# A change to a kernel

A Trainium2 kernel in raw Bass. Each change is traced through the code before it is run; then its result is given, and at the end why.

## The inputs

From the reference program:

~~~python
D_MODEL = 1024
BATCH = 1
SEQ = 1024
DEPTH = 2
DEC_BATCH = 8
DEC_SEQ = 8
PAST_LEN = 256
PAGE_SIZE = 128
N_A_LAYERS = DEPTH // 2
N_B_LAYERS = DEPTH - N_A_LAYERS
D_FF = 4 * D_MODEL
EPS = 1e-6
A_HEADS = 8
A_DK = D_MODEL // A_HEADS
A_DV = D_MODEL // A_HEADS
A_QK_W = A_HEADS * A_DK
A_V_W = A_HEADS * A_DV
A_CONV = 4
A_CHUNK = 64
A_CONV_W = 2 * A_QK_W + A_V_W
A_IN_W = A_CONV_W + A_V_W + 2 * A_HEADS
B_HEADS = 8
B_HD = D_MODEL // (2 * B_HEADS)
B_QK_W = B_HEADS * 2 * B_HD
B_V_W = B_HEADS * 2 * B_HD
ROPE_THETA = 500000.0
ROT_DIM = B_HD // 4
Q_BLOCK = 128
kernel_name = "yoco_gdn_diffattn_step"
~~~

The reference program's inputs, by name, type and shape:

~~~text
x_prompt: float32 [1, 1024, 1024]
x_sample: float32 [8, 8, 1024]
cache_k: float32 [20, 128, 8, 2, 64]
cache_v: float32 [20, 128, 8, 128]
page_table: int32 [8, 2]
state_delta: float32 [1, 8, 8, 128, 128]
state_conv: float32 [1, 8, 3, 3072]
ln_mix: float32 [2, 1024]
ln_mlp: float32 [2, 1024]
w_up: float32 [2, 1024, 4096]
w_down: float32 [2, 4096, 1024]
w_in_a: float32 [1, 1024, 4112]
conv_a: float32 [1, 4, 3072]
a_log: float32 [1, 8]
dt_bias: float32 [1, 8]
o_norm_a: float32 [1, 128]
w_out_a: float32 [1, 1024, 1024]
ln_kv: float32 [1024]
w_kv: float32 [1024, 2048]
k_norm: float32 [64]
w_q_b: float32 [1, 1024, 1024]
q_norm_b: float32 [1, 64]
lam_q1: float32 [1, 64]
lam_k1: float32 [1, 64]
lam_q2: float32 [1, 64]
lam_k2: float32 [1, 64]
subln_b: float32 [1, 128]
w_out_b: float32 [1, 1024, 1024]
~~~

## The kernel

This version passes the check below. Parts that the changes do not touch are left out, as marked.

~~~python
import math
import numpy as np
import concourse.bass as bass
from concourse import mybir
F32 = mybir.dt.float32
F32R = mybir.dt.float32r
BF16 = mybir.dt.bfloat16
I32 = mybir.dt.int32
ALU = mybir.AluOpType
ACT = mybir.ActivationFunctionType
AX = mybir.AxisListType
ds = bass.ds
P = 128
D = 1024
KC = D // P
SEQ = 1024
NB, NQ = 8, 8
NS = NB * NQ
T = SEQ + NS
GRP = 364
TP = 3 * GRP
WIDTH = [GRP, GRP, T - 2 * GRP]
H = 8
# ... lines 24 to 26 left out
TAPS = 4
CONVW = 3 * D
U = SEQ // P + 1
UW = U * P
NG = 3
GW = 3 * P
LV = 7
HB = P // 2
B_HD = 64
# ... lines 36 to 41 left out
NEG = -1e30
def causal_mask():
    j, i = np.arange(P)[:, None], np.arange(P)[None, :]
    prompt = (i >= j).astype(np.float32)
    sample = ((i >= j) & (i // NQ == j // NQ)).astype(np.float32)
    return np.stack([prompt, prompt, prompt, sample], 1)
def level_masks():
    j, i = (np.arange(P) % HB)[:, None], np.arange(HB)[None, :]
    out = []
    for l in range(LV - 1):
        b = 1 << l
        out.append(-((i // (2 * b) == j // (2 * b)) & (i % (2 * b) >= b) & (j % (2 * b) < b)).astype(np.float32))
    out.append((i == j).astype(np.float32))
    return np.stack(out, 1)
# ... lines 56 to 67 left out
        self.sem, self.per = nc.alloc_semaphore(name), per
    def at(self, i, k=None):
        v = i * self.per + (self.per if k is None else k)
        return max(v, 0) if isinstance(v, int) else v
class Slab:
    def __init__(self, n0, per=0, j=0):
        self.args = (n0, per, j)
        self.slot = n0 % 2
        self.n = n0 + per * j
        self.half = n0 // 2 + (per // 2) * j
# ... lines 78 to 80 left out
def program(nc, x_prompt, x_sample, cache_k, cache_v, page_table, state_delta, state_conv,
# ... lines 82 to 87 left out
    class Region:
        def __init__(self, at):
            self.at = at
        def tensor(self, name, shape, dt=F32):
            size = int(np.prod(shape[1:])) * (2 if dt == BF16 else 4)
            t = nc.alloc_sbuf_tensor_at(name, shape, dt, offset=base + self.at)
            self.at += (size + 31) // 32 * 32
            assert self.at <= top, (name, self.at, top)
            return t
    mem = Region(0)
# ... lines 98 to 101 left out
    RAW = [mem.tensor(f"w_raw{s}", [P, KC, P]) for s in range(2)]
# ... lines 103 to 105 left out
    IDENT = mem.tensor("ident", [P, P])
    ONES = mem.tensor("ones", [P, P])
    PAR = mem.tensor("params", [P, 44])
    cw_at = mem.at
    CW = mem.tensor("conv_w", [P, TAPS, 3, H])
    LAM = mem.tensor("lam", [P, 2])
# ... lines 112 to 115 left out
    PS = nc.alloc_psum_tensor("ps", [P, 8, 512], F32)
# ... lines 117 to 121 left out
    def load_slab(sp, s, src, wide=False):
        dst = RAW[s.slot][:, :, :]
        if wide:
            dst = dst.rearrange("p (k a) c -> p k (a c)", a=2)
        sp.wait_ge(w_lo.sem, w_lo.at(s.n - 2))
        sp.dma_start(dst, src).then_inc(w_dma[s.slot], 16)
# ... lines 128 to 134 left out
    def hi_slab(act, s):
        act.wait_ge(w_scaled.sem, w_scaled.at(s.n))
        act.wait_ge(w_used.sem, w_used.at(s.n - 2))
        nc.scalar.activation(WH[s.slot][:, :, :], RAW[s.slot][:, :, :], ACT.Copy).then_inc(w_hi.sem, 1)
    def lo_slab(dve, s):
        dve.wait_ge(w_hi.sem, w_hi.at(s.n))
        nc.vector.tensor_tensor(WL[s.slot][:, :, :], RAW[s.slot][:, :, :], WH[s.slot][:, :, :].bitcast(F32),
                                ALU.subtract).then_inc(w_lo.sem, 1)
    def slab_products(s, bank, xh, xl, ks, chunks, cols=None, first=True, last=True):
# ... lines 144 to 156 left out
    block_stack = block_cm.__enter__()
    mem = Region(work_at)
# ... lines 159 to 165 stand in the diff
    SSC = mem.tensor("sum_sq_token", [P, U])
    DIAG = [mem.tensor(f"diag{i}", [P, P]) for i in range(2)]
    SQ0 = mem.tensor("sq_token", [P, D])
    keep = Region(top - 12288)
    INC = keep.tensor("inc", [P, 4, P])
    LMASK = keep.tensor("level_masks", [P, LV, HB])
    BM = keep.tensor("batch_mask", [NS, NB])
    SCT = keep.tensor("state_conv_t", [P, 3, H, NB, TAPS - 1])
    HSA = keep.tensor("head_scalars_all", [P, H, 6, U])
    HS = keep.tensor("head_scalars", [P, 6, U])
    E8A = keep.tensor("sample_decay_all", [P, H, NB])
    E8 = keep.tensor("sample_decay", [P, NB])
    CWH = keep.tensor("conv_w_head", [P, TAPS, 3])
    TAIL = keep.tensor("conv_tail", [P, 3, 27])
    TAILT = keep.tensor("conv_tail_t", [27, 3, P])
    c_in = nc.alloc_semaphore("constants_in")
    r_in = nc.alloc_semaphore("rows_in")
    x_in = [nc.alloc_semaphore(f"x_in{i}") for i in range(4)]
    s_tr = Steps(nc, "start_transposed")
    s_cp = Steps(nc, "start_copied")
    t_tr = Steps(nc, "xy_transposed")
    t_hi = Steps(nc, "x_hi_and_y_copied_by_scalar")
    t_lo = Steps(nc, "x_lo_and_y_copied_by_vector")
    t_ss = Steps(nc, "x_sum_sq")
    t_dg = Steps(nc, "x_diag")
    t_bc = Steps(nc, "x_sum_bcast")
    l_dv = Steps(nc, "lam_vector")
# ... lines 193 to 236 stand in the diff
                mm = nc.tensor.transpose(PS[:, b + k // 4, (k % 4) * P:(k % 4) * P + w],
                                         XIN[t % 4][0:w, k * P:(k + 1) * P], IDENT[0:w, 0:w])
# ... lines 239 to 257 stand in the diff
        nc.tensor.matmul(PS[:, t // 4, (t % 4) * P:(t % 4) * P + w], ONES[0:w, :], DIAG[t % 2][0:w, 0:w],
                         start=True, stop=True).then_inc(t_bc.sem, 1)
    def exp_ln_set():
        nc.scalar.preload_act_table_set("natural_log_exp_and_others")
    def start_scalar(act):
# ... lines 263 to 269 stand in the diff
            nc.scalar.activation(SQ0[0:w, :], XIN[t % 4][0:w, :], ACT.Square,
                                 accum_out=SSC[0:w, t:t + 1]).then_inc(t_ss.sem, 1)
            act.wait_ge(t_tr.sem, t_tr.at(t))
            b = 4 + 2 * (t % 2)
            for half in range(2):
# ... lines 275 to 299 stand in the diff
            dve.wait_ge(t_bc.sem, t_bc.at(t - 2))
            nc.vector.tensor_scalar(DIAG[t % 2][0:w, 0:w], IDENT[0:w, 0:w], SSC[0:w, t:t + 1], None,
                                    ALU.mult).then_inc(t_dg.sem, 1)
            dve.wait_ge(t_hi.sem, t_hi.at(t))
            b = 4 + 2 * (t % 2)
            for half in range(2):
                c = (slice(None), slice(4 * half, 4 * half + 4), slice(t * P, t * P + w))
# ... lines 307 to 313 stand in the diff
        dve.wait_ge(l_ac.sem, l_ac.at(0))
        nc.vector.tensor_tensor(LSC[:, 6:7], LSC[:, 3:4], LSC[:, 2:3], ALU.subtract).then_inc(l_dv.sem, 1)
# ... lines 316 to 321 stand in the diff
    QKV = [mem.tensor(f"{n}_t", [P, UW]) for n in "qkv"]
    ZS = mem.tensor("z_silu", [P, TP])
    QD = mem.tensor("q_decayed", [P, UW])
    a_lt = mem.at
    LT = mem.tensor("lower_t", [P, U, HB])
    LX = mem.tensor("lower_cross_t", [HB, U, HB])
    a_at = mem.at
# ... lines 329 to 332 left out
    UI = mem.tensor("inverse_t", [P, U, P])
    a_y = mem.at
    YY = mem.tensor("half_product", [P, U, HB])
    mem.at = a_y + UW * 4
    ATT = mem.tensor("attn_t", [P, U, P])
    a_k = mem.at
    KB = mem.tensor("k_scaled", [P, U, P])
    KD = mem.tensor("k_decayed", [P, U, P])
# ... lines 341 to 346 left out
    assert mem.at <= top - 12288, (mem.at, top - 12288)
    SB8 = Region(a_lt).tensor("state_sample", [P, NB, P])
    SQ = Region(a_at).tensor("squares", [P, TP])
    WT = Region(a_t).tensor("w_t", [P, U, P])
    DT = Region(a_u).tensor("decay_t", [P, UW])
# ... lines 352 to 358 stand in the diff
    BAF = mem.tensor("ba_features", [P, TP])
    BA = mem.tensor("ba", [P, U, 16])
    GT = [mem.tensor(f"gate{i}", [P, H, U]) for i in range(4)]
    ADT = mem.tensor("a_log_dt", [P, 2, H])
# ... lines 363 to 427 stand in the diff
        act.wait_ge(g_act.sem, g_act.at(2))
        nc.scalar.activation(GT[2][:, :, :], GT[2][:, :, :], ACT.Exp, scale=-1.0).then_inc(g_act.sem, 1)
# ... lines 430 to 436 stand in the diff
        nc.scalar.activation(HSA[:, :, 5, :], PS[:, 6, 0:U * H].rearrange("p (u h) -> p h u", h=H),
# ... lines 438 to 463 stand in the diff
        dve.wait_ge(g_act.sem, g_act.at(5))
        step(nc.vector.tensor_scalar(GT[0][:, :, :], GT[0][:, :, :], 1.0, None, ALU.add))
        step(nc.vector.reciprocal(HSA[:, :, 1, :], GT[0][:, :, :]))
        step(nc.vector.scalar_tensor_tensor(GT[2][:, :, :], GT[1][:, :, :], 0.0, GT[2][:, :, :], ALU.max, ALU.add))
        step(nc.vector.tensor_tensor(GT[2][:, :, :], GT[2][:, :, :],
                                     ADT[:, 0, :].unsqueeze(2).to_broadcast([P, H, U]), ALU.mult))
        step(nc.vector.tensor_scalar(HSA[:, :, 0, :], GT[2][:, :, :], -1.0, None, ALU.mult))
        nc.vector.memset(HSA[NS:P, :, 0, U - 1:U], 0.0)
# ... lines 472 to 490 stand in the diff
    a_cv = Steps(nc, "conv_taps", TAPS)
# ... lines 492 to 543 left out
    def b3(bank, n=3):
# ... lines 545 to 553 left out
    TI, UC = TU[:, 0], TU[:, 1]
# ... lines 555 to 557 left out
    def load_in(sp, g, s):
        load_slab(sp, in_slab(g, s), w_in_a[0, :, ds(s * D + g * P, P)].rearrange("(k p) c -> p k c", p=P))
# ... lines 560 to 564 left out
    def next_head_loads(sp, g):
        if isinstance(g, int) and g == H - 1:
            proj_a.first_loads(sp)
        else:
# ... lines 569 to 575 stand in the diff
        tails_out(sp, 0)
    def delta_sync(sp, h, g):
        if g is not None:
            load_in(sp, g, 2)
# ... lines 580 to 583 left out
        if g is not None:
            load_in(sp, g, 3)
# ... lines 586 to 673 left out
    def delta_levels_tensor(pe, h):
        def half(r):
            L, G = r // 3 + 1, r % 3
# ... lines 677 to 695 left out
        def join(r):
            L, G = r // 3 + 1, r % 3
# ... lines 698 to 758 left out
    def scan_sample_u(pe, h):
        pe.wait_ge(d_uc.sem, d_uc.at(h, U - 1))
        pe.wait_ge(d_si, 16 * h + 16)
        last = U - 1
# ... lines 763 to 766 left out
        mm = nc.tensor.matmul(PS[:, 3, 0:NS], VB[:, last, :], UI[:, last, 0:NS], start=False, stop=True,
                              skip_group_check=True)
        mm.then_inc(d_pu.sem, 1)
    def scan_sample_o(pe, h):
        last = U - 1
        pe.wait_ge(d_uc.sem, d_uc.at(h, U))
        pe.wait_ge(d_oc.sem, d_oc.at(h, U - 1))
        nc.tensor.transpose(PS[:, 4, 0:P], U8T[:, :], IDENT[:, :]).then_inc(d_pu.sem, 1)
# ... lines 775 to 779 left out
        mm = nc.tensor.matmul(PS[:, 3, 0:NS], U8[:, :], ATT[0:NS, last, 0:NS], start=False, stop=True,
                              skip_group_check=True)
        mm.then_inc(d_po.sem, 1)
    def scan_sample_state(pe, h):
        last = U - 1
# ... lines 785 to 790 left out
    def first_products(pe, n):
        for b in range(3):
            pe.wait_ge(a_ev.sem, a_ev.at(n.n, b + 1) - 4)
            for t, (w, x) in enumerate(((WH, XH), (WH, XL), (WL, XH))):
                nc.tensor.matmul(PS[:, b, 0:GRP], w[n.slot][:, 0, :], x[:, 0, b * GRP:(b + 1) * GRP],
                                 start=t == 0, stop=False)
    def delta_first_window_tensor(pe):
        for s in range(4):
            n = in_slab(0, s)
            pe.wait_ge(w_lo.sem, w_lo.at(n.n))
# ... lines 801 to 806 stand in the diff
                    tail_tensor(pe, 0)
# ... lines 808 to 881 left out
    def delta_main_scalar(act, h, slab):
        act.wait_ge(d_pu.sem, d_pu.at(h, 0))
        for G in range(NG):
            act.wait_ge(d_df.sem, d_df.at(h, G + 1))
            for x in range(3):
                u = 3 * G + x
                ins = nc.scalar.activation(DB[:, cols(u)], DT[:, cols(u)], ACT.Exp, bias=HS[:, 0, u:u + 1])
# ... lines 889 to 895 left out
        for G in range(NG):
# ... lines 897 to 901 left out
            for x in range(3):
                u = 3 * G + x
                ins = nc.scalar.activation(KD[:, u, :], PS[:, G, cols(x)], ACT.Copy, scale=HS[:, 4, u:u + 1])
            ins.then_inc(d_vk.sem, 1)
        for r in range(NR):
            L, G = r // 3 + 1, r % 3
# ... lines 908 to 915 left out
            rows = slice(0, P) if L < LV - 1 else half_rows(1)
            nc.scalar.activation(gc(YY, G, n)[rows], PS[rows, G, 0:n * HB], ACT.Copy).then_inc(d_yc.sem, 1)
            if L == LV - 1:
                for v in range(2):
                    q = half_rows(v)
                    ins = nc.scalar.activation(g3(UI, G)[q, :, hcols(v)], UC[q, 3 * G:3 * G + 3, :], ACT.Copy)
                ins.then_inc(d_dc.sem, 1)
        for G in range(NG):
            act.wait_ge(d_pw.sem, d_pw.at(h, G + 1))
            act.wait_ge(d_py.sem, d_py.at(h))
            nc.scalar.activation(g3(WT, G), b3(G), ACT.Copy, scale=-1.0).then_inc(d_wc.sem, 1)
    def u_scalar(act, h, t):
# ... lines 928 to 932 left out
        nc.scalar.activation(UU[t % 2][:, :], PS[:, 3, 0:P], ACT.Copy, scale=HS[:, 1, t:t + 1]).then_inc(d_uc.sem, 1)
    def sample_u_t_scalar(act, h):
        act.wait_ge(d_pu.sem, d_pu.at(h, U))
        nc.scalar.activation(U8T[:, :], PS[:, 3, 0:P], ACT.Copy).then_inc(d_uc.sem, 1)
    def sample_u_scalar(act, h):
        act.wait_ge(d_pu.sem, d_pu.at(h))
        nc.scalar.activation(U8[:, :], PS[0:NS, 4, 0:P], ACT.Copy, scale=HS[0:NS, 1, U - 1:U]).then_inc(d_uc.sem, 1)
    def o_scalar(act, h, t):
# ... lines 941 to 943 left out
        w = tile_width(t)
# ... lines 945 to 951 stand in the diff
                exp_ln_set()
            elif s == 2:
                act.wait_ge(a_si.sem, a_si.at(0, 1))
                norm_square(act, q_sq, QKV[0][:, 0:TP])
# ... lines 956 to 1030 left out
    def delta_main_vector(dve, h, slab):
        dve.wait_ge(d_pu.sem, d_pu.at(h, 0))
        def differences(G):
            dve.wait_ge(d_pg.sem, d_pg.at(h, G + 1))
            for x in range(3):
                u = 3 * G + x
                ins = nc.vector.tensor_scalar(DT[:, cols(u)], PS[:, G, cols(x)], HS[:, 2, u:u + 1], 0.0,
# ... lines 1038 to 1065 left out
        for r in range(NR):
            L, G = r // 3 + 1, r % 3
# ... lines 1068 to 1112 left out
    def conv_tap(dve, h, g, s, w):
        i = 3 * g + s
        if w == 0:
            dve.wait_ge(a_ev.sem, a_ev.at(4 * g + s))
            if s == 0 and h is not None:
                dve.wait_ge(d_kk.sem, d_kk.at(h))
                dve.wait_ge(d_tk.sem, d_tk.at(h))
        else:
            dve.wait_ge(a_cv.sem, a_cv.at(i, w))
        for out, src in ((QKV[s][:, 0:SEQ], RP[s % 2][:, w:w + SEQ]),
                         (QKV[s][:, SEQ:T].rearrange("p (b q) -> p b q", b=NB), RS[s % 2][:, :, w:w + NQ])):
            if w == 0:
                ins = nc.vector.tensor_scalar(out, src, CWH[:, w, s:s + 1], None, ALU.mult)
            else:
                ins = nc.vector.scalar_tensor_tensor(out, src, CWH[:, w, s:s + 1], out, ALU.mult, ALU.add)
        ins.then_inc(a_cv.sem, 1)
    def evacuate(dve, g, s):
        n = in_slab(g, s).n
        if s == 3:
            dve.wait_ge(o_mu.sem, o_mu.at(g - 1, 1))
            dve.wait_ge(w_used.sem, w_used.at(n))
            for b in range(3):
                c = slice(b * GRP, (b + 1) * GRP)
                nc.vector.tensor_tensor(ZS[:, c], PS[:, b, 0:GRP], RSTD[:, c], ALU.mult).then_inc(a_ev.sem, 1 + b // 2)
            return
        p, q = RP[s % 2], RS[s % 2]
        o = TAPS - 1
        if s == 2:
            dve.wait_ge(a_cv.sem, a_cv.at(3 * g))
        else:
            dve.wait_ge(a_cv.sem, a_cv.at(3 * g - 1))
        nc.vector.tensor_copy(q[:, :, 0:o], SCT[:, s, ds(g, 1), :, :].rearrange("p a b w -> p (a b) w"))
        dve.wait_ge(w_used.sem, w_used.at(n))
        for b in range(2):
            nc.vector.tensor_tensor(p[:, o + b * GRP:o + (b + 1) * GRP], PS[:, b, 0:GRP], RSTD[:, b * GRP:(b + 1) * GRP],
                                    ALU.mult).then_inc(a_ev.sem, 1)
        r = SEQ - 2 * GRP
        nc.vector.tensor_tensor(p[:, o + 2 * GRP:o + SEQ], PS[:, 2, 0:r], RSTD[:, 2 * GRP:SEQ], ALU.mult)
        nc.vector.tensor_tensor(q[:, :, o:o + NQ], PS[:, 2, r:r + NS].rearrange("p (b q) -> p b q", b=NB),
                                RSTD[:, SEQ:T].rearrange("p (b q) -> p b q", b=NB), ALU.mult).then_inc(a_ev.sem, 1)
        dve.wait_ge(a_ev.sem, a_ev.at(n, 3))
        nc.vector.tensor_copy(TAIL[:, s, 0:o], p[:, SEQ:SEQ + o])
        nc.vector.tensor_copy(TAIL[:, s, o:o + NB * o].rearrange("p (b w) -> p b w", b=NB),
                              q[:, :, NQ:NQ + o]).then_inc(a_ev.sem, 1)
    def evacuate_q(dve, g, b):
# ... lines 1158 to 1160 left out
        bank = NEXT_BANK[b]
# ... lines 1162 to 1172 left out
        nc.vector.tensor_tensor(q[:, :, o:o + NQ], PS[:, bank, r:r + NS].rearrange("p (b q) -> p b q", b=NB),
                                RSTD[:, SEQ:T].rearrange("p (b q) -> p b q", b=NB), ALU.mult).then_inc(a_ev.sem, 1)
# ... lines 1175 to 1177 left out
        nc.vector.tensor_copy(TAIL[:, 0, o:o + NB * o].rearrange("p (b w) -> p b w", b=NB),
                              q[:, :, NQ:NQ + o]).then_inc(a_ev.sem, 1)
    def qk_normed(dve, g, s):
        dve.wait_ge(q_ln.sem, q_ln.at(2 * g + s))
        src = QKV[s][:, 0:TP]
        nc.vector.scalar_tensor_tensor(src, src, DH ** -0.5 if s == 0 else 1.0, RN[:, :], ALU.mult,
                                       ALU.mult).then_inc(q_mu.sem, 1)
    def conv_weights(dve, g):
        dve.wait_ge(a_cv.sem, a_cv.at(3 * g - 1))
        nc.vector.tensor_copy(CWH[:, :, :], CW[:, :, :, ds(g, 1)].rearrange("p w s a -> p w (s a)")).then_inc(a_cw.sem, 1)
        dve.wait_ge(a_cw.sem, a_cw.at(g))
    def head_scalars(dve, g):
        nc.vector.tensor_scalar(E8[:, :], E8A[:, ds(g, 1), :].rearrange("p a b -> p (a b)"), 1.0, None, ALU.mult)
# ... lines 1191 to 1205 stand in the diff
                head_scalars(dve, 0)
            evacuate(dve, 0, s)
        qk_normed(dve, 0, 1)
    def gate_o(dve, h, step):
        o = MIX[:, ds(h, 1), :].rearrange("p a c -> p (a c)")
        if step == 0:
# ... lines 1212 to 1253 left out
    def delta_main_gpsimd(pool, h):
        pool.wait_ge(d_pu.sem, d_pu.at(h, 0))
        for L in range(LV - 1):
            for G in range(NG):
# ... lines 1258 to 1269 left out
                if L == 3:
                    m = 0 if G < 2 else 1
                    nc.gpsimd.tensor_tensor(g3(ATT, G), g3(ATT, G), INC[:, m:m + 3, :], ALU.mult).then_inc(d_am.sem, 1)
                nc.gpsimd.tensor_tensor(AT[:, L % 3, 3 * G:3 * G + n, :], g3(LT, G, n),
                                        LMASK[:, L:L + 1, :].to_broadcast([P, n, HB]), ALU.mult).then_inc(d_at.sem, 1)
# ... lines 1275 to 1284 left out
    def delta_window_gpsimd(pool, h, g):
# ... lines 1286 to 1291 left out
        nc.gpsimd.tensor_tensor(UZ[:, :, :], U8[:, :].unsqueeze(1).to_broadcast([NS, NB, P]),
                                BM[:, :].unsqueeze(2).to_broadcast([NS, NB, P]), ALU.mult).then_inc(d_uz.sem, 1)
        pool.wait_ge(d_po.sem, d_po.at(h))
        pool.wait_ge(d_si, 16 * h + 16)
        nc.gpsimd.tensor_tensor(SB8[:, :, :], SB8[:, :, :], bc(E8[:, :]), ALU.mult).then_inc(d_uz.sem, 1)
    def over_delta_heads(eng, body):
# ... lines 1298 to 1304 stand in the diff
        over_delta_heads(sp, body)
# ... lines 1306 to 1311 stand in the diff
            delta_levels_tensor(pe, h)
            delta_window_tensor(pe, h, h + 1)
# ... lines 1314 to 1317 left out
    def delta_all_scalar(act):
        hi_slab(act, Slab(0))
# ... lines 1320 to 1324 left out
        over_delta_heads(act, body)
        delta_main_scalar(act, H - 1, None)
# ... lines 1327 to 1332 stand in the diff
            dve.wait_ge(q_mu.sem, q_mu.at(2 * h + 1))
            delta_main_vector(dve, h, in_slab(h + 1, 1))
            delta_window_vector(dve, h, h + 1)
        over_delta_heads(dve, body)
# ... lines 1337 to 1345 stand in the diff
            scale_slab(pool, in_slab(h + 1, 1), G_MIX0)
            delta_main_gpsimd(pool, h)
# ... lines 1348 to 1351 left out
    mem = Region(mix_at)
    OL = mem.tensor("mix_lo", [P, H, TP], F32R)
    mem = Region(mix_at)
    HID0 = [mem.tensor(f"hidden0_{n}", [P, 4, TP], F32R) for n in ("hi", "lo")]
    mem = Region(work_at)
# ... lines 1357 to 1362 left out
    mem = Region(work_at)
# ... lines 1364 to 1393 left out
        def tensor(self, pe):
            def body(j):
                for s in range(2):
                    n = self.slab(j, s)
                    pe.wait_ge(w_lo.sem, w_lo.at(n.n))
                    pe.wait_ge(self.free.sem, self.free.at(2 * j + s - 2))
                    for k in range(KC):
                        if j == 0 and s == 0:
                            pe.wait_ge(self.lo.sem, self.lo.at(k))
                        mm = slab_products(n, 3 * s, OH, OL, [k], KC)
                    mm.then_inc(w_used.sem, 1)
            for j in range(KC // 2):
                body(j)
# ... lines 1407 to 1513 left out
        def tensor(self, pe):
            def body(part, kind, g, par, s, n, o, op, u, up, d, after):
                first = part == "head" and s == 0
                pe.wait_ge(w_lo.sem, w_lo.at(n.n))
                if kind == "up":
                    pe.wait_ge(self.free.sem, self.free.at(o - 2))
                    for k in range(KC):
                        if first:
                            self.before.x_ready(pe, k)
                        mm = slab_products(n, 3 * op, XH, XL, [k], KC)
                    mm.then_inc(w_used.sem, 1)
                    if first:
                        pe.wait_ge(self.before.sums.sem, self.before.sums.at(KC - 1))
                        for c in range(3):
                            if c == 2:
                                pe.wait_ge(self.rs.sem, self.rs.at(0, 1))
                            nc.tensor.matmul(PS[:, 6 + c % 2, 0:WIDTH[c]], ONES[:, :], SQA[:, c * GRP:c * GRP + WIDTH[c]],
                                             start=True, stop=True).then_inc(self.ss.sem, 1)
                    return
                if s == 0:
                    pe.wait_ge(self.lo.sem, self.lo.at(4 * g + 3))
                for a in range(2):
                    pe.wait_ge(self.free.sem, self.free.at(o + a - 2))
                    mm = slab_products(n, 3 * ((op + a) % 2), HID[par][0], HID[par][1], range(4), 4,
                                       cols=slice(a * P, (a + 1) * P))
                    mm.then_inc(self.half.sem if a == 0 else w_used.sem, 1)
            self.run(pe, body)
# ... lines 1541 to 1627 left out
    mem = Region(work_at)
# ... lines 1629 to 1633 left out
    KS = [KS0, KS1]
# ... lines 1635 to 1642 left out
    PT = [mem.tensor(f"probs_t{i}", [P, SEQ // P, P]) for i in range(2)]
# ... lines 1644 to 1663 left out
    VR = MIX[:, H - 1, :]
# ... lines 1665 to 1711 left out
    def att_load(sp, j, a, s):
        src = w_q_b[0] if s == 1 else w_kv
# ... lines 1714 to 1726 left out
    def att_sync(sp):
# ... lines 1728 to 1733 left out
        for n, full in enumerate((np.eye(P), np.where(k > q, NEG, 0.0))):
            for part in range(2):
                rows = full[part * B_HD:(part + 1) * B_HD]
# ... lines 1737 to 1739 left out
        for dst, a, name in ((COS[:, :], tables[:, 0], "c_cos"), (SIN[:, :], tables[:, 1], "c_sin"),
                             (BO64[:, :], np.kron(np.eye(2), np.ones((B_HD, B_HD))), "c_map_ones"),
                             (STK[:, :], np.concatenate([np.eye(NS)] * 2), "c_stack"),
                             (MASKF[:, :], mask, "c_masks")):
# ... lines 1744 to 1748 left out
        def key_pages(h, before=None):
            head = ds(h, 1)
            for n in range(NB * NPG):
                src = cache_k[pages[n], :, head, :, :].rearrange("a t b m d -> (a t b) (m d)")
# ... lines 1753 to 1768 left out
        def body(j, a):
            h = 2 * j + a
            last = is_head(j, a, H - 1)
# ... lines 1772 to 1774 left out
            for n in range(NB * NPG):
                src = cache_v[pages[n], :, head, :].rearrange("a t b d -> (a t b) d")
# ... lines 1777 to 1879 left out
        mm = nc.tensor.matmul(PS[:, 6, SUMS:SUMS + w], ONES[:, :], SQO[p % 2][:, 0:w], start=True, stop=i == NT)
# ... lines 1881 to 2307 left out
        for step in range(3):
# ... lines 2309 to 2312 left out
        for step in range(3):
# ... lines 2314 to 2538 left out
~~~

## The check

Each version is built for the chip and then run in the instruction-level simulator with its race detector on. The run must end, and the outputs must be finite and agree with the reference within bounds. A version can fail by a data race, a semaphore race, a deadlock, NaN or inf, wrong values, a read of memory that it has not written, or a refusal by the build. The simulator fills memory that was never written with NaN and refuses most reads of bytes that still belong to an earlier tile.

## Change 1, to the kernel above

~~~diff
--- before.py
+++ after.py
@@ -159,7 +159,7 @@
     XIN = [mem.tensor(f"x_in{i}", [P, D]) for i in range(4)]
     PROWS = mem.tensor("param_rows", [44, P])
     CROWS = mem.tensor("conv_rows", [TAPS * 3 * H, P])
-    SROWS = mem.tensor("state_conv_rows", [NB * (TAPS - 1), CONVW])
+    SROWS = mem.tensor("state_conv_rows", [4 * NB * (TAPS - 1), CONVW // 4])
     LROW = mem.tensor("lam_row", [1, 2, 2, B_HD])
     LPROD = mem.tensor("lam_prod", [1, 2, B_HD])
     LSC = mem.tensor("lam_scalars", [1, 8])
@@ -193,44 +193,63 @@
     l_ac = Steps(nc, "lam_scalar")
     n_ln = Steps(nc, "rstd_steps")
     pads = Steps(nc, "pads_set")
-    N_CONST, N_ROWS = 5, 17
+    N_CONST, N_ROWS = 16, 9
     def tile_width(t):
         return P if t < SEQ // P else NS
+    def x_rows_in(sp, t):
+        if t >= 4:
+            sp.wait_ge(t_tr.sem, t_tr.at(t - 4))
+            sp.wait_ge(t_ss.sem, t_ss.at(t - 4))
+        w = tile_width(t)
+        src = x_prompt[0, t * P:(t + 1) * P, :] if t < U - 1 else x_sample.rearrange("b q d -> (b q) d")
+        sp.dma_start(XIN[t % 4][0:w, :], src).then_inc(x_in[t % 4], 16)
+    def x_in_at(t):
+        return 16 * (t // 4 + 1) + (16 if t % 4 == 0 else 0)
     def start_sync(sp):
-        def const(dst, a, name):
-            sp.dma_start(dst, nc.inline_tensor(np.ascontiguousarray(a), name).ap()).then_inc(c_in, 16)
-        const(IDENT[:, :], np.eye(P, dtype=np.float32), "c_ident")
-        xs = x_sample.rearrange("b q d -> (b q) d")
-        for t in range(U):
-            if t == 4:
-                const(ONES[:, :], np.ones((P, P), np.float32), "c_ones")
-                rows = [(0, ln_mix[0]), (8, ln_mix[1]), (16, ln_mlp[0]), (24, ln_mlp[1]), (32, ln_kv)]
-                for r, v in rows:
-                    sp.dma_start(PROWS[r:r + KC, :], v.rearrange("(k c) -> k c", c=P)).then_inc(r_in, 16)
-                sp.dma_start(PROWS[40:41, :], o_norm_a).then_inc(r_in, 16)
-                sp.dma_start(PROWS[41:42, :], subln_b).then_inc(r_in, 16)
-                for m in range(2):
-                    c = slice(m * B_HD, (m + 1) * B_HD)
-                    sp.dma_start(PROWS[42:43, c], k_norm.rearrange("(a c) -> a c", a=1)).then_inc(r_in, 16)
-                    sp.dma_start(PROWS[43:44, c], q_norm_b).then_inc(r_in, 16)
-                sp.dma_start(CROWS[:, :], conv_a[0].rearrange("w (r c) -> (w r) c", c=P)).then_inc(r_in, 16)
-                sp.dma_start(SROWS[:, :], state_conv[0].rearrange("b w c -> (b w) c")).then_inc(r_in, 16)
-                for n, v in enumerate((lam_q1, lam_k1, lam_q2, lam_k2)):
-                    sp.dma_start(LROW[:, n // 2, n % 2, :], v).then_inc(r_in, 16)
-                const(INC[:, :, :], causal_mask(), "c_inc")
-                const(LMASK[:, :, :], level_masks(), "c_levels")
-                const(BM[:, :], np.repeat(np.eye(NB, dtype=np.float32), NQ, 0), "c_batch")
-            if t >= 4:
-                sp.wait_ge(t_tr.sem, t_tr.at(t - 4))
-                sp.wait_ge(t_ss.sem, t_ss.at(t - 4))
-            w = tile_width(t)
-            src = x_prompt[0, t * P:(t + 1) * P, :] if t < U - 1 else xs
-            sp.dma_start(XIN[t % 4][0:w, :], src).then_inc(x_in[t % 4], 16)
+        def inline(dst, a, name):
+            return sp.dma_start(dst, nc.inline_tensor(np.ascontiguousarray(a.astype(np.float32)), name).ap())
+        inline(IDENT[:, :], np.eye(P), "c_ident").then_inc(x_in[0], 16)
+        x_rows_in(sp, 0)
+        x_rows_in(sp, 1)
+        for r, v in ((0, ln_mix), (16, ln_mlp)):
+            sp.dma_start(PROWS[r:r + 16, :], v.rearrange("l (k c) -> (l k) c", c=P)).then_inc(r_in, 16)
+        sp.dma_start(PROWS[32:40, :], ln_kv.rearrange("(k c) -> k c", c=P)).then_inc(r_in, 16)
+        sp.dma_start(PROWS[40:41, :], o_norm_a).then_inc(r_in, 16)
+        sp.dma_start(PROWS[41:42, :], subln_b).then_inc(r_in, 16)
+        for m in range(2):
+            c = slice(m * B_HD, (m + 1) * B_HD)
+            sp.dma_start(PROWS[42:43, c], k_norm.rearrange("(a c) -> a c", a=1)).then_inc(r_in, 16)
+            sp.dma_start(PROWS[43:44, c], q_norm_b).then_inc(r_in, 16)
+        x_rows_in(sp, 2)
+        x_rows_in(sp, 3)
+        end = 4 * D + 2 * H
+        sp.dma_start(WBR[:, :, :], w_in_a[0, :, end - P:end].rearrange("(k p) c -> p k c", p=P)).then_inc(gp, 16)
+        x_rows_in(sp, 4)
+        load_in(sp, 0, 0)
+        x_rows_in(sp, 5)
+        sp.dma_start(CROWS[:, :], conv_a[0].rearrange("w (r c) -> (w r) c", c=P)).then_inc(c_in, 16)
+        for q in range(4):
+            c = slice(q * CONVW // 4, (q + 1) * CONVW // 4)
+            sp.dma_start(SROWS[q * 24:(q + 1) * 24, :], state_conv[0].rearrange("b w c -> (b w) c")[:, c]).then_inc(c_in, 16)
+        sp.dma_start(ADT[:, 0, :], a_log[0, :].partition_broadcast(P)).then_inc(c_in, 16)
+        sp.dma_start(ADT[:, 1, :], dt_bias[0, :].partition_broadcast(P)).then_inc(c_in, 16)
+        x_rows_in(sp, 6)
+        for n, v in enumerate((lam_q1, lam_k1, lam_q2, lam_k2)):
+            sp.dma_start(LROW[:, n // 2, n % 2, :], v).then_inc(c_in, 16)
+        x_rows_in(sp, 7)
+        x_rows_in(sp, 8)
+        load_in(sp, 0, 1)
+        inline(INC[:, :, :], causal_mask(), "c_inc").then_inc(c_in, 16)
+        inline(LMASK[:, :, :], level_masks(), "c_levels").then_inc(c_in, 16)
+        inline(BM[:, :], np.repeat(np.eye(NB), NQ, 0), "c_batch").then_inc(c_in, 16)
+        inline(BO8[:, :], np.kron(np.eye(P // NQ), np.ones((NQ, NQ))), "c_batch_ones").then_inc(c_in, 16)
+        bm = np.zeros((P, NB))
+        bm[:NS] = np.repeat(np.eye(NB), NQ, 0)
+        inline(BMF[:, :], bm, "c_batch_mask").then_inc(c_in, 16)
     def start_tensor(pe):
-        pe.wait_ge(c_in, 16 * N_CONST)
         for t in range(U):
             w = tile_width(t)
-            pe.wait_ge(x_in[t % 4], 16 * (t // 4 + 1))
+            pe.wait_ge(x_in[t % 4], x_in_at(t))
             pe.wait_ge(t_lo.sem, t_lo.at(t - 2))
             b = 4 + 2 * (t % 2)
             for k in range(KC):
@@ -239,19 +258,19 @@
             mm.then_inc(t_tr.sem, 1)
             if t >= 1:
                 sum_bcast(pe, t - 1)
+            if t == 3:
+                pe.wait_ge(r_in, 16 * N_ROWS)
+                nc.tensor.transpose(PS[:, 3, 0:44], PROWS[:, :], IDENT[0:44, 0:44]).then_inc(s_tr.sem, 1)
         sum_bcast(pe, U - 1)
-        pe.wait_ge(r_in, 16 * N_ROWS)
-        nc.tensor.transpose(PS[:, 3, 0:44], PROWS[:, :], IDENT[0:44, 0:44]).then_inc(s_tr.sem, 1)
+    def start_rows_tensor(pe):
+        pe.wait_ge(c_in, 16 * N_CONST)
         pe.wait_ge(s_cp.sem, s_cp.at(0))
-        nc.tensor.transpose(PS[:, 3, 0:96], CROWS[:, :], IDENT[0:96, 0:96]).then_inc(s_tr.sem, 1)
+        nc.tensor.transpose(PS[:, 3, 0:96], CROWS[:, :], IDENT[0:96, 0:96])
+        for c in range(6):
+            dst = PS[:, 3, (c + 1) * 96:(c + 2) * 96] if c < 2 else PS[:, 7, (c - 2) * 96:(c - 1) * 96]
+            nc.tensor.transpose(dst, SROWS[:, c * P:(c + 1) * P], IDENT[0:96, 0:96])
         pe.wait_ge(l_dv.sem, l_dv.at(4))
-        pe.wait_ge(s_cp.sem, s_cp.at(1))
-        nc.tensor.matmul(PS[:, 3, 0:2], ONES[0:1, :], LSC[:, 4:6], start=True, stop=True).then_inc(s_tr.sem, 1)
-        pe.wait_ge(t_lo.sem, t_lo.at(U - 1))
-        for r in range(24):
-            mm = nc.tensor.transpose(PS[:, 4 + r // 12, (r % 12) * 24:(r % 12) * 24 + 24],
-                                     SROWS[:, r * P:(r + 1) * P], IDENT[0:24, 0:24])
-        mm.then_inc(s_tr.sem, 1)
+        nc.tensor.matmul(PS[:, 7, 384:386], ONES[0:1, :], LSC[:, 4:6], start=True, stop=True).then_inc(s_tr.sem, 1)
     def sum_bcast(pe, t):
         pe.wait_ge(t_dg.sem, t_dg.at(t))
         w = tile_width(t)
@@ -263,7 +282,7 @@
         exp_ln_set()
         for t in range(U):
             w = tile_width(t)
-            act.wait_ge(x_in[t % 4], 16 * (t // 4 + 1))
+            act.wait_ge(x_in[t % 4], x_in_at(t))
             if t == 0:
                 act.wait_ge(pads.sem, pads.at(0))
             act.wait_ge(t_ss.sem, t_ss.at(t - 1))
@@ -275,25 +294,32 @@
                 ins = nc.scalar.activation(XH[:, 4 * half:4 * half + 4, t * P:t * P + w],
                                            PS[:, b + half, :].rearrange("p (k c) -> p k c", k=4)[:, :, 0:w], ACT.Copy)
             ins.then_inc(t_hi.sem, 1)
-        act.wait_ge(s_tr.sem, s_tr.at(0))
-        nc.scalar.activation(PAR[:, :], PS[:, 3, 0:44], ACT.Copy).then_inc(s_cp.sem, 1)
-        act.wait_ge(s_tr.sem, s_tr.at(1))
-        nc.scalar.activation(CW[:, :, :, :].rearrange("p a b c -> p (a b c)"), PS[:, 3, 0:96], ACT.Copy).then_inc(s_cp.sem, 1)
+            if t == 3:
+                act.wait_ge(s_tr.sem, s_tr.at(0))
+                nc.scalar.activation(PAR[:, :], PS[:, 3, 0:44], ACT.Copy).then_inc(s_cp.sem, 1)
+            elif t == 6:
+                act.wait_ge(g_pool.sem, g_pool.at(0))
+                nc.scalar.activation(WBH[:, :, :], WBR[:, :, :], ACT.Copy).then_inc(g_act.sem, 1)
+    def start_rows_scalar(act):
         act.wait_ge(l_dv.sem, l_dv.at(1))
         nc.scalar.activation(LSC[:, 2:4], LSC[:, 0:2], ACT.Exp).then_inc(l_ac.sem, 1)
-        act.wait_ge(s_tr.sem, s_tr.at(2))
-        nc.scalar.activation(LAM[:, :], PS[:, 3, 0:2], ACT.Copy).then_inc(s_cp.sem, 1)
-        act.wait_ge(s_tr.sem, s_tr.at(3))
-        nc.scalar.activation(SCT[:, :, :, :, :].rearrange("p s h b w -> p (s h b w)").rearrange("p (k c) -> p k c", k=2),
-                             PS[:, 4:6, 0:288], ACT.Copy).then_inc(s_cp.sem, 1)
+        hi_slab(act, Slab(1))
+        act.wait_ge(s_tr.sem, s_tr.at(1))
+        nc.scalar.activation(CW[:, :, :, :].rearrange("p a b c -> p (a b c)"), PS[:, 3, 0:96], ACT.Copy)
+        tails = SCT[:, :, :, :, :].rearrange("p s h b w -> p (s h) (b w)").rearrange("p (q c) r -> p c q r", q=4)
+        for c in range(6):
+            rows = PS[:, 3, (c + 1) * 96:(c + 2) * 96] if c < 2 else PS[:, 7, (c - 2) * 96:(c - 1) * 96]
+            ins = nc.scalar.activation(tails[:, c], rows.rearrange("p (q r) -> p q r", q=4), ACT.Copy)
+        ins.then_inc(s_cp.sem, 1)
+        nc.scalar.activation(LAM[:, :], PS[:, 7, 384:386], ACT.Copy).then_inc(s_cp.sem, 1)
     def start_vector(dve):
         nc.vector.memset(XH[:, :, T:TP].bitcast(F32), 0.0)
         nc.vector.memset(XL[:, :, T:TP].bitcast(F32), 0.0)
         nc.vector.memset(MIX[:, :, T:TP], 0.0)
         nc.vector.memset(RSTD[:, T:TP], 0.0)
         nc.vector.memset(PS[:, 2:4, WIDTH[2]:GRP], 0.0)
+        nc.vector.memset(ONES[:, :], 1.0)
         nc.vector.memset(SSC[:, :], 0.0).then_inc(pads.sem, 1)
-        dve.wait_ge(c_in, 16 * N_CONST)
         for t in range(U):
             w = tile_width(t)
             dve.wait_ge(t_ss.sem, t_ss.at(t))
@@ -307,7 +333,10 @@
                 ins = nc.vector.tensor_tensor(XL[c], PS[:, b + half, :].rearrange("p (k c) -> p k c", k=4)[:, :, 0:w],
                                               XH[c].bitcast(F32), ALU.subtract)
             ins.then_inc(t_lo.sem, 1)
-        dve.wait_ge(r_in, 16 * N_ROWS)
+            if t == 6:
+                gates_split_vector(dve)
+    def start_rows_vector(dve):
+        dve.wait_ge(c_in, 16 * N_CONST)
         nc.vector.tensor_tensor(LPROD[:, :, :], LROW[:, :, 0, :], LROW[:, :, 1, :], ALU.mult).then_inc(l_dv.sem, 1)
         dve.wait_ge(l_dv.sem, l_dv.at(0))
         nc.vector.tensor_reduce(LSC[:, 0:2], LPROD[:, :, :], AX.X, ALU.add).then_inc(l_dv.sem, 1)
@@ -316,6 +345,7 @@
         dve.wait_ge(l_dv.sem, l_dv.at(2))
         for c, sign in ((4, 1.0), (5, -1.0)):
             nc.vector.tensor_scalar(LSC[:, c:c + 1], LSC[:, 6:7], -LAM_INIT, sign, ALU.add, ALU.mult).then_inc(l_dv.sem, 1)
+        lo_slab(dve, Slab(1))
     mem = Region(work_at)
     RP = [mem.tensor(f"conv_in_prompt{i}", [P, TAPS - 1 + SEQ]) for i in range(2)]
     RS = [mem.tensor(f"conv_in_sample{i}", [P, NB, TAPS - 1 + NQ]) for i in range(2)]
@@ -352,7 +382,7 @@
     DB = Region(a_y).tensor("decay_beta_t", [P, UW])
     UZ = Region(a_y).tensor("u_by_batch", [NS, NB, P])
     RN = Region(a_k).tensor("head_rstd", [P, TP])
-    mem = Region(a_lt)
+    mem = Region(a_at + 4384)
     WBR = mem.tensor("w_ba_raw", [P, KC, P])
     WBH = mem.tensor("w_ba_hi", [P, KC, P], F32R)
     WBL = mem.tensor("w_ba_lo", [P, KC, P], F32R)
@@ -363,65 +393,55 @@
     GZ = mem.tensor("g_by_batch", [P, H, NB])
     BO8 = mem.tensor("batch_ones", [P, P])
     BMF = mem.tensor("batch_mask_full", [P, NB])
+    assert mem.at <= a_k
     gp = nc.alloc_semaphore("gate_in")
     g_pool = Steps(nc, "gate_pool")
     g_pe = Steps(nc, "gate_pe")
     g_act = Steps(nc, "gate_scalar")
     g_dve = Steps(nc, "gate_vector")
     g_bf = Steps(nc, "gate_features")
-    def gates_sync(sp):
-        sp.wait_ge(t_dg.sem, t_dg.at(U - 1))
-        sp.wait_ge(s_cp.sem, s_cp.at(3))
-        end = 4 * D + 2 * H
-        sp.dma_start(WBR[:, :, :], w_in_a[0, :, end - P:end].rearrange("(k p) c -> p k c", p=P)).then_inc(gp, 16)
-        sp.dma_start(ADT[:, 0, :], a_log[0, :].partition_broadcast(P)).then_inc(gp, 16)
-        sp.dma_start(ADT[:, 1, :], dt_bias[0, :].partition_broadcast(P)).then_inc(gp, 16)
-        bo = np.kron(np.eye(P // NQ), np.ones((NQ, NQ))).astype(np.float32)
-        sp.dma_start(BO8[:, :], nc.inline_tensor(bo, "c_batch_ones").ap()).then_inc(gp, 16)
-        bm = np.zeros((P, NB), np.float32)
-        bm[:NS] = np.repeat(np.eye(NB, dtype=np.float32), NQ, 0)
-        sp.dma_start(BMF[:, :], nc.inline_tensor(bm, "c_batch_mask").ap()).then_inc(gp, 16)
     def gates_gpsimd(pool):
         pool.wait_ge(s_cp.sem, s_cp.at(0))
-        pool.wait_ge(gp, 80)
+        pool.wait_ge(gp, 16)
         nc.gpsimd.tensor_tensor(WBR[:, :, :], WBR[:, :, :],
                                 gain(G_MIX0).unsqueeze(2).to_broadcast([P, KC, P]), ALU.mult).then_inc(g_pool.sem, 1)
     def gates_tensor(pe):
         pe.wait_ge(g_dve.sem, g_dve.at(0))
         pe.wait_ge(t_lo.sem, t_lo.at(U - 1))
-        pe.wait_ge(s_cp.sem, s_cp.at(3))
         for k in range(KC):
             for t, (w, x) in enumerate(((WBH, XH), (WBH, XL), (WBL, XH))):
                 for g in range(3):
                     mm = nc.tensor.matmul(PS[:, 4 + g, 0:WIDTH[g]], w[:, k, :], x[:, k, g * GRP:g * GRP + WIDTH[g]],
                                           start=(k == 0 and t == 0), stop=(k == KC - 1 and t == 2))
         mm.then_inc(g_pe.sem, 1)
+    def gates_to_token_tensor(pe):
         pe.wait_ge(g_bf.sem, g_bf.at(0))
-        pe.wait_ge(n_ln.sem, n_ln.at(1))
         for u in range(U):
             w = tile_width(u)
-            mm = nc.tensor.transpose(PS[0:w, u // 3, (u % 3) * P:(u % 3 + 1) * P], BAF[:, u * P:u * P + w],
+            mm = nc.tensor.transpose(PS[0:w, 4 + u // 3, (u % 3) * P:(u % 3 + 1) * P], BAF[:, u * P:u * P + w],
                                      IDENT[:, :])
         mm.then_inc(g_pe.sem, 1)
+    def gates_sums_tensor(pe):
         pe.wait_ge(g_dve.sem, g_dve.at(10))
-        for u in range(U):
-            nc.tensor.matmul(PS[:, 5, u * H:(u + 1) * H], INC[:, 0 if u < U - 1 else 3, :], HSA[:, :, 0, u],
-                             start=True, stop=True)
-        for u in range(U):
-            nc.tensor.matmul(PS[:, 6, u * H:(u + 1) * H], ONES[:, :] if u < U - 1 else BO8[:, :], HSA[:, :, 0, u],
-                             start=True, stop=True)
+        prompt = HSA[:, :, 0, 0:U - 1].rearrange("p h u -> p u h")
+        sample = HSA[:, :, 0, U - 1]
+        last = slice((U - 1) * H, U * H)
+        nc.tensor.matmul(PS[:, 5, 0:(U - 1) * H], INC[:, 0, :], prompt, start=True, stop=True)
+        nc.tensor.matmul(PS[:, 5, last], INC[:, 3, :], sample, start=True, stop=True)
+        nc.tensor.matmul(PS[:, 6, 0:(U - 1) * H], ONES[:, :], prompt, start=True, stop=True)
+        nc.tensor.matmul(PS[:, 6, last], BO8[:, :], sample, start=True, stop=True)
         pe.wait_ge(g_dve.sem, g_dve.at(11))
+        pe.wait_ge(s_cp.sem, s_cp.at(2))
         nc.tensor.matmul(PS[:, 7, 0:H * NB], ONES[:, :], GZ[:, :, :].rearrange("p h b -> p (h b)"),
                          start=True, stop=True).then_inc(g_pe.sem, 1)
     def gates_scalar(act):
-        act.wait_ge(g_pool.sem, g_pool.at(0))
-        nc.scalar.activation(WBH[:, :, :], WBR[:, :, :], ACT.Copy).then_inc(g_act.sem, 1)
         act.wait_ge(t_bc.sem, t_bc.at(U - 1))
         nc.scalar.activation(RSTD[:, 0:SEQ].rearrange("p (a c) -> p a c", a=2), PS[:, 0:2, :], ACT.Ln,
                              scale=1.0 / D, bias=EPS).then_inc(n_ln.sem, 1)
         nc.scalar.activation(RSTD[:, SEQ:T], PS[:, 2, 0:NS], ACT.Ln, scale=1.0 / D, bias=EPS).then_inc(n_ln.sem, 1)
         act.wait_ge(n_ln.sem, n_ln.at(1))
         nc.scalar.activation(RSTD[:, 0:T], RSTD[:, 0:T], ACT.Exp, scale=-0.5).then_inc(n_ln.sem, 1)
+        start_rows_scalar(act)
         act.wait_ge(g_dve.sem, g_dve.at(4))
         nc.scalar.activation(GT[0][:, :, :], GT[0][:, :, :], ACT.Exp, scale=-1.0).then_inc(g_act.sem, 1)
         nc.scalar.activation(GT[2][:, :, :], GT[1][:, :, :], ACT.Abs).then_inc(g_act.sem, 1)
@@ -430,7 +450,7 @@
         act.wait_ge(g_act.sem, g_act.at(3))
         nc.scalar.activation(GT[2][:, :, :], GT[2][:, :, :], ACT.Ln, bias=1.0).then_inc(g_act.sem, 1)
         nc.scalar.activation(ADT[:, 0, :], ADT[:, 0, :], ACT.Exp).then_inc(g_act.sem, 1)
-        act.wait_ge(g_dve.sem, g_dve.at(13))
+        act.wait_ge(g_dve.sem, g_dve.at(14))
         nc.scalar.activation(HSA[:, :, 0, :], GT[0][:, :, :], ACT.Ln).then_inc(g_act.sem, 1)
         nc.scalar.activation(HSA[:, :, 3, :], HSA[:, :, 2, :], ACT.Exp).then_inc(g_act.sem, 1)
         nc.scalar.activation(HSA[:, :, 4, :], GT[3][:, :, :], ACT.Exp).then_inc(g_act.sem, 1)
@@ -438,26 +458,27 @@
                              ACT.Exp).then_inc(g_act.sem, 1)
         nc.scalar.activation(E8A[:, :, :], PS[:, 7, 0:H * NB].rearrange("p (h b) -> p h b", b=NB),
                              ACT.Exp).then_inc(g_act.sem, 1)
+    def gate_step(dve, i, ins):
+        ins.then_inc(g_dve.sem, 1)
+        dve.wait_ge(g_dve.sem, g_dve.at(i))
+    def gates_split_vector(dve):
+        dve.wait_ge(g_act.sem, g_act.at(0))
+        gate_step(dve, 0, nc.vector.tensor_tensor(WBL[:, :, :], WBR[:, :, :], WBH[:, :, :].bitcast(F32), ALU.subtract))
+        gate_step(dve, 1, nc.vector.memset(BA[:, :, :], 0.0))
     def gates_vector(dve):
-        n = [0]
+        n = [2]
         def step(ins):
-            ins.then_inc(g_dve.sem, 1)
+            gate_step(dve, n[0], ins)
             n[0] += 1
-            dve.wait_ge(g_dve.sem, g_dve.at(n[0] - 1))
-        dve.wait_ge(s_cp.sem, s_cp.at(3))
-        dve.wait_ge(g_act.sem, g_act.at(0))
-        step(nc.vector.tensor_tensor(WBL[:, :, :], WBR[:, :, :], WBH[:, :, :].bitcast(F32), ALU.subtract))
-        step(nc.vector.memset(BA[:, :, :], 0.0))
         dve.wait_ge(n_ln.sem, n_ln.at(2))
         dve.wait_ge(g_pe.sem, g_pe.at(0))
-        dve.wait_ge(gp, 80)
         nc.vector.tensor_tensor(grouped(BAF[:, :]), banks(4), grouped(RSTD[:, :]), ALU.mult).then_inc(g_bf.sem, 1)
         dve.wait_ge(g_pe.sem, g_pe.at(1))
         for g in range(3):
             m = 3 if g < 2 else 2
             nc.vector.tensor_copy(BA[:, 3 * g:3 * g + m, :],
-                                  PS[:, g, 0:m * P].rearrange("p (u c) -> p u c", u=m)[:, :, P - 2 * H:P])
-        step(nc.vector.tensor_copy(BA[0:NS, U - 1, :], PS[0:NS, 2, 3 * P - 2 * H:3 * P]))
+                                  PS[:, 4 + g, 0:m * P].rearrange("p (u c) -> p u c", u=m)[:, :, P - 2 * H:P])
+        step(nc.vector.tensor_copy(BA[0:NS, U - 1, :], PS[0:NS, 6, 3 * P - 2 * H:3 * P]))
         step(nc.vector.tensor_copy(GT[0][:, :, :], BA[:, :, 0:H].rearrange("p u h -> p h u")))
         step(nc.vector.tensor_tensor(GT[1][:, :, :], BA[:, :, H:2 * H].rearrange("p u h -> p h u"),
                                      ADT[:, 1, :].unsqueeze(2).to_broadcast([P, H, U]), ALU.add))
@@ -472,19 +493,25 @@
         step(nc.vector.memset(HSA[NS:P, :, 1, U - 1:U], 0.0))
         step(nc.vector.tensor_tensor(GZ[:, :, :], HSA[:, :, 0, U - 1:U].to_broadcast([P, H, NB]),
                                      BMF[:, :].unsqueeze(1).to_broadcast([P, H, NB]), ALU.mult))
+        for i in range(2):
+            nc.vector.memset(RP[i][:, 0:TAPS - 1], 0.0)
+        for i in range(3):
+            nc.vector.memset(QKV[i][:, T:UW], 0.0)
+        step(nc.vector.memset(QD[:, T:UW], 0.0))
+        assert n[0] == 13, n[0]
+    def gates_sums_vector(dve):
+        n = [13]
+        def step(ins):
+            gate_step(dve, n[0], ins)
+            n[0] += 1
         dve.wait_ge(g_pe.sem, g_pe.at(2))
         step(nc.vector.tensor_copy(HSA[:, :, 2, :], PS[:, 5, 0:U * H].rearrange("p (u h) -> p h u", h=H)))
         step(nc.vector.tensor_tensor(GT[3][:, :, :], PS[:, 6, 0:U * H].rearrange("p (u h) -> p h u", h=H),
                                      HSA[:, :, 2, :], ALU.subtract))
         dve.wait_ge(g_act.sem, g_act.at(10))
         step(nc.vector.tensor_scalar(HSA[:, :, 0, :], HSA[:, :, 0, :], -1.0, None, ALU.mult))
-        nc.vector.memset(HSA[NS:P, :, 0, U - 1:U], NEG)
-        for i in range(2):
-            nc.vector.memset(RP[i][:, 0:TAPS - 1], 0.0)
-        for i in range(3):
-            nc.vector.memset(QKV[i][:, T:UW], 0.0)
-        step(nc.vector.memset(QD[:, T:UW], 0.0))
-        assert n[0] == 16, n[0]
+        step(nc.vector.memset(HSA[NS:P, :, 0, U - 1:U], NEG))
+        assert n[0] == 17, n[0]
     a_ev = Steps(nc, "conv_in_ready", 4)
     a_un = Steps(nc, "next_q_unit_products", 2)
     a_cw = Steps(nc, "conv_w_ready")
@@ -569,7 +596,7 @@
             load_in(sp, g + 1, 0)
             load_in(sp, g + 1, 1)
     def delta_first_sync(sp):
-        for s in range(4):
+        for s in range(2, 4):
             load_in(sp, 0, s)
         next_head_loads(sp, 0)
         sp.wait_ge(a_tc.sem, a_tc.at(0))
@@ -801,6 +828,10 @@
             if s == 0:
                 pe.wait_ge(n_ln.sem, n_ln.at(1))
             for k in range(KC):
+                if s == 0 and k == 3:
+                    gates_to_token_tensor(pe)
+                if s == 1 and k == 1:
+                    gates_sums_tensor(pe)
                 if s == 2 and 2 <= k < 5:
                     pe_norm(pe, q_pe, q_sq, q_ln, 0, k - 2)
                 if s == 3 and k == 4:
@@ -945,7 +976,7 @@
         nc.scalar.activation(OR[:, t * P:t * P + w],
                              PS[:, 4 if t < U - 1 else 3, 0:w], ACT.Copy).then_inc(d_oc.sem, 1)
     def delta_first_window_scalar(act):
-        for s in range(4):
+        for s in range(1, 4):
             hi_slab(act, Slab(s + 1))
             if s == 1:
                 silu(act, 0, 0)
@@ -1191,15 +1222,16 @@
         nc.vector.tensor_scalar(HS[:, :, :], HSA[:, ds(g, 1), :, :].rearrange("p a s u -> p (a s) u"), 1.0,
                                 None, ALU.mult).then_inc(d_hs.sem, 1)
     def delta_first_window_vector(dve):
+        dve.wait_ge(s_cp.sem, s_cp.at(1))
         conv_weights(dve, 0)
-        for s in range(4):
-            if s > 0:
-                conv_tap(dve, None, 0, s - 1, 0)
-                conv_tap(dve, None, 0, s - 1, 1)
+        evacuate(dve, 0, 0)
+        gates_sums_vector(dve)
+        for s in range(1, 4):
+            conv_tap(dve, None, 0, s - 1, 0)
+            conv_tap(dve, None, 0, s - 1, 1)
             lo_slab(dve, Slab(s + 1))
-            if s > 0:
-                conv_tap(dve, None, 0, s - 1, 2)
-                conv_tap(dve, None, 0, s - 1, 3)
+            conv_tap(dve, None, 0, s - 1, 2)
+            conv_tap(dve, None, 0, s - 1, 3)
             if s == 2:
                 qk_normed(dve, 0, 0)
             if s == 3:
@@ -1298,7 +1330,6 @@
         for h in range(H - 1):
             body(h)
     def delta_all_sync(sp):
-        gates_sync(sp)
         delta_first_sync(sp)
         def body(h):
             delta_sync(sp, h, h + 1)
@@ -1306,6 +1337,7 @@
         delta_sync(sp, H - 1, None)
     def delta_all_tensor(pe):
         gates_tensor(pe)
+        start_rows_tensor(pe)
         delta_first_window_tensor(pe)
         def body(h):
             delta_pre_tensor(pe, h)
@@ -1327,6 +1359,7 @@
         delta_window_scalar(act, H - 1, None)
     def delta_all_vector(dve):
         lo_slab(dve, Slab(0))
+        start_rows_vector(dve)
         gates_vector(dve)
         delta_first_window_vector(dve)
         def body(h):
@@ -1337,9 +1370,8 @@
         delta_main_vector(dve, H - 1, None)
         delta_window_vector(dve, H - 1, None)
     def delta_all_gpsimd(pool):
-        pool.wait_ge(s_cp.sem, s_cp.at(0))
+        gates_gpsimd(pool)
         scale_slab(pool, Slab(0), G_MIX0)
-        gates_gpsimd(pool)
         for s in range(4):
             scale_slab(pool, Slab(s + 1), G_MIX0)
         def body(h):
~~~

### Trace

1. The hunks in order.
- SROWS goes from [24, 3072] to [96, 768].
- start_sync: IDENT shares `x_in[0]` with row tile 0, ONES is no longer loaded, and N_CONST/N_ROWS become 16 and 9. WBR, ADT, BO8, BMF and slabs 0 and 1 are loaded early.
- start_tensor: the PROWS transpose moves to t == 3. start_rows_tensor puts CROWS and SROWS in banks 3 and 7, and LAM in bank 7.
- start_scalar: PAR at t == 3, WBH at t == 6, the rest in start_rows_scalar with `hi_slab(act, Slab(1))`; s_cp now has steps 0 to 2.
- start_vector: memset of ONES, WBL at t == 6, start_rows_vector with `lo_slab(dve, Slab(1))`.
- The gate buffers move from a_lt to a_at + 4384.
- Gates: the token transpose goes from banks 0-2 to 4-6, the sums become four matmuls in banks 5 and 6, and g_dve is renumbered to 17 steps.
- First window: token transpose at s 0 k 3, sums at s 1 k 1, loops start one slab later.
- Engine programs: gates_sync is gone, Pool runs the gates before slab 0.

2. Counts of the input semaphores. r_in: ln_mix, ln_mlp, ln_kv, o_norm, subln and 2 x 2 norms = 9. c_in: CROWS 1, SROWS 4, ADT 2, LROW 4, INC, LMASK, BM, BO8, BMF 5 = 16. Both match. `x_in_at`: t=0 gives 32, t=4 gives 48, t=8 gives 64, t=1 gives 16, t=7 gives 32. Can 32 be met with one of IDENT and tile 0 incomplete? Each adds exactly 16, and tile 4 is issued only after `t_tr.at(0)` and `t_ss.at(0)`, which follow the wait for 32 on both PE and ACT. The Trainium skill's page on DMA warns that an intermediate count says nothing; 32 is the full total here.

3. Readers of IDENT and ONES. DVE lost its c_in wait and reads IDENT for DIAG. It first waits `t_ss.at(t)`, which ACT increments after x_in[0] >= 32, so IDENT has landed. ONES is written before the SSC memset that increments pads; PE first reads it in sum_bcast(0), after t_dg(0) from a later DVE instruction. That DVE instruction waits t_ss(0), and ACT at t=0 waits pads. The chain is complete.

4. Start loop, t=3. PE waits r_in 144 and writes PS bank 3, 0:44. sum_bcast uses banks 0 to 2. The memset of columns 360:364 in bank 3 is behind pads. ACT waits s_tr(0), writes PAR, s_cp(0). Pool waits s_cp(0) and gp 16, scales WBR, g_pool(0). At t=6 ACT waits g_pool(0), writes WBH; DVE waits g_act(0), writes WBL. SP issued WBR before tile 4, whose only waits are on tile 0. No cycle. PE at t=8 needs t_lo(6), which precedes gates_split_vector.

5. Space, in bytes from work_at. Start buffers: XIN 16384, PROWS and CROWS to 17408, SROWS (768 x 4 = 3072) to 20480, LROW 21504, LPROD 22016, LSC 22048, SSC 22112, DIAG 23136, SQ0 27232. Window: RP 8256, RS 8960, QKV 22784, ZS 27168, QD 31776 = a_lt. LT and LX add 4608, so a_at = 36384. WBR starts at 40768, beyond 27232, so the early DMA touches no start buffer. SQ takes a_at to a_at + 4384, exactly up to WBR. Gate total: 12288 + 4384 + 576 + 1152 + 64 + 256 + 512 + 32 = 19264, end 60032. a_k depends on lines left out; UI, the YY span and ATT alone give 36384 + 13824 = 50208, so the hidden buffers must supply 9824. WT and DT, aliased at a_t and a_u, suggest two of them, and AT (3 x 2304) plus TU (2 x 2304) would give 11520. This cannot be fully formed, but the assert looks satisfied.

6. Moved memsets. QKV[1][:, T:UW] covers bytes 17920 to 18176, inside SROWS. Could PE still be reading SROWS? DVE has passed `g_pe.at(1)`, which PE increments in the first window, after start_rows_tensor. QKV[2]'s tail at 22528 to 22784 lies on DIAG, last read by sum_bcast(8), also earlier on PE. RP's three columns lie on XIN[0] and XIN[1]; their ACT readers are behind t_ss(8). QKV[0]'s tail lies on XIN[3], likewise finished.

7. start_rows layout. SROWS partition q*24 + r, column block c, is channel block 6q + c. `"p (q c) r -> p c q r"` with q=4 gives [P, 6, 4, 24], and the PS columns are q*24 + r. The mapping agrees with (s h) = 6q + c. Bank 3 holds 0:96, 96:192, 192:288; bank 7 holds 0:384 and 384:386, all within 512. Each transpose or start matmul overwrites, so the has_written clearing costs nothing. Bank 7 was last read for t=7, and PE passed t_lo(8) in gates_tensor. PAR's read of bank 3 is behind s_cp(0).

8. Deadlock search around the lambda chain. DVE: lo_slab(0) needs w_hi(0); ACT issues hi_slab(0) first, after Pool scales slab 0. DVE computes l_dv 0 and 1, then waits l_ac(0). ACT, after the RSTD steps, waits l_dv(1), does Exp, then hi_slab(1), whose w_used target is not positive. DVE reaches l_dv(4), then lo_slab(1). PE waits l_dv(4), increments s_tr(1), and ACT copies CW, SCT, LAM. This closes.

9. Gate numbering. Steps: 0 WBL, 1 BA, 2 BA rows, 3 GT0, 4 GT1, 5 to 9 up to HSA 0, 10 memset, 11 GZ, 12 QD, 13 HSA 2, 14 GT3, 15 negate, 16 NEG. Asserts 13 and 17 agree. ACT waits 4 and 14; PE waits 0, 10, 11. g_act: 0 WBH, 1 to 5, then 6 to 10, against waits 5 and 10. Correct.

10. Window interplay. PE at s=0: n_ln(1), slab products in banks 0-2, and at k=3 g_bf(0), then banks 4-6. BAF needs g_pe(0) and n_ln(2), neither depending on slab 0's products. DVE evacuates slab 0, then gates_sums_vector waits g_pe(2). PE at s=1 needs w_lo(1), already done; at k=1 it needs g_dve 10 and 11, done before evacuation, and s_cp(2). ACT waits g_dve(14) before hi_slab(2). No loop. The call of `first_products`, whose a_ev wait comes before s=1 reuses banks 0-2, is in lines left out, but evacuate(0, 0) precedes gates_sums_vector either way.

11. Bank collisions. Sums in 5 and 6 follow DVE's BA reads through g_dve(10). Bank 7 waits s_cp(2), after ACT's LAM read. ACT's reads of 6 and 7 must end before PE's norm at s=2: PE needs w_lo(2), issued by DVE after g_act(10). Bank 3's SCT reads are covered by s_cp(2) too. Closed.

12. Legality of the batched sums. The moving operand `HSA[:, :, 0, 0:U-1].rearrange("p h u -> p u h")` is [128, 8, 8] with steps 1 and 54; the output is [128, 64] flat. Element counts are equal, and the order u*8 + h fits the readers `"p (u h) -> p h u"`. Partitions come from dim 0. Whether the builder wants equal shapes rather than equal counts is not stated; the Trainium skill does not say. INC and BO8 are behind PE's c_in wait, HSA behind g_dve(10).

13. Remaining readers. conv_weights and the SCT copy follow `s_cp.at(1)`, and CW precedes SCT on ACT. ADT, BMF and LROW are behind DVE's c_in wait; ACT's ADT Exp follows g_dve(4). Every printed s_cp.at(3) is removed.

14. Weighing. No printed line yields a fault. The riskiest new access is the memset of QKV[1]'s tail over SROWS, closed by `dve.wait_ge(g_pe.sem, g_pe.at(1))`. Residual risks are the flat output of the batched matmul and the hidden part of a_k. The forecast is a pass.

Verdict before the run: it passes the check (chance of passing: 84 in 100).

### Result

The version passed the check. It also gave the right result on a Trainium2 chip.

## Why change 1 passed

A near version failed with a data race:

~~~text
PsumBankConflict: PSUM bank conflict (core 0): Activation READ(ps) and the earlier PE WRITE(ps) both use PSUM bank 7, partitions 0-31, and nothing orders them: the earlier instruction is PE instruction #162 and engine Activation is only synchronized with PE instructions through #161.
Prior Instruction I-2005 :  PE Matmult wait:S[lam_vector]>=5 out=[dt.float32@ps_set+3968:[[4096, 128], [1, 2]]] in=[dt.float32@lam_scalars_74_set+4:[[8, 1], [1, 2]], dt.float32@ones_60_set:[[128, 1], [1, 128]]] start_tensor_calc=True stop_tensor_calc=True tile_size=(32, 128) tile_position=(0, 0)  update:S[start_transposed]++1
[cut]
~~~

From that version to this one:

~~~diff
--- before.py
+++ after.py
@@ -269,6 +269,5 @@
         for c in range(6):
             dst = PS[:, 3, (c + 1) * 96:(c + 2) * 96] if c < 2 else PS[:, 7, (c - 2) * 96:(c - 1) * 96]
-            mm = nc.tensor.transpose(dst, SROWS[:, c * P:(c + 1) * P], IDENT[0:96, 0:96])
-        mm.then_inc(s_tr.sem, 1)
+            nc.tensor.transpose(dst, SROWS[:, c * P:(c + 1) * P], IDENT[0:96, 0:96])
         pe.wait_ge(l_dv.sem, l_dv.at(4))
         nc.tensor.matmul(PS[:, 7, 384:386], ONES[0:1, :], LSC[:, 4:6], start=True, stop=True).then_inc(s_tr.sem, 1)
@@ -313,5 +312,4 @@
             ins = nc.scalar.activation(tails[:, c], rows.rearrange("p (q r) -> p q r", q=4), ACT.Copy)
         ins.then_inc(s_cp.sem, 1)
-        act.wait_ge(s_tr.sem, s_tr.at(2))
         nc.scalar.activation(LAM[:, :], PS[:, 7, 384:386], ACT.Copy).then_inc(s_cp.sem, 1)
     def start_vector(dve):
~~~

The easiest place to break is PSUM bank 7. PE writes SROWS transposes there and then the lambda matmul `PS[:, 7, 384:386]`, while ACT reads the same bank for SCT. Different columns do not help: the Trainium skill's PSUM page orders engines by bank and quadrant.

Here the only increment after these writes sits on the last one: `nc.tensor.matmul(PS[:, 7, 384:386], ...).then_inc(s_tr.sem, 1)`. ACT's `act.wait_ge(s_tr.sem, s_tr.at(1))` therefore covers the CROWS and SROWS transposes and the lambda matmul, since the skill states that matmuls complete in program order. LAM needs no further wait.

The near version put `mm.then_inc(s_tr.sem, 1)` on the last SROWS transpose. ACT could then read bank 7 while PE was still to write the lambda pair. The message names that write: PE #162, waiting on `lam_vector`, with ACT synchronized only through #161. The ACT read it names is likely an SCT copy from bank 7, because the LAM copy had its own wait, `s_tr.at(2)`. The rule is in the message and on the PSUM page. The bank-7 part of PE's later gate sums is held back by `pe.wait_ge(s_cp.sem, s_cp.at(2))`.

The trace in hindsight. Step 8 decides it: "increments s_tr(1), and ACT copies CW, SCT, LAM", with that increment after `l_dv.at(4)`. It was written as a deadlock check. Step 7 listed bank 7's columns and step 11 checked only later writes, so the race between ACT's SCT reads and PE's lambda write was never posed as a question. Step 14 named the QKV[1] tail over SROWS instead; `g_pe.at(1)` does close that.

Step 5 guessed at left-out buffers; the pass settles that `assert mem.at <= a_k` holds. Step 12's doubt is settled: the flat 64-column output is accepted. Step 10 left the call of `first_products` unseen; no fault arose from it.

To carry over. When several PE results are packed into one PSUM bank and another engine evacuates them, check that the semaphore increment it waits for is on the last PE write to that bank or on a later matmul, or that the PE writes after that increment wait for the reader, even where the columns are disjoint.
